# A change to a kernel

A Trainium2 kernel in raw Bass. Each change is traced through the code before it is run; then its result is given, and at the end why.

## The inputs

From the reference program:

~~~python
D_MODEL = 1024
BATCH = 1
SEQ = 512
DEPTH = 1
CHUNK = 64
N_META = 16
EPS = 1e-6
POOL_WIDTH = 512
POOL_GROUPS = 4
POOL_GROUP_DIM = POOL_WIDTH // POOL_GROUPS
POOL_WINDOWS = (2, 4, 8, 16)
GLA_HEADS = 4
GLA_DK = 64
GLA_DV = 128
GLA_KEY = GLA_HEADS * GLA_DK
GLA_VAL = GLA_HEADS * GLA_DV
GLA_GATE_RANK = 16
GLA_TAU = 16.0
D_FF = 4 * D_MODEL
IN_SIZES = (POOL_WIDTH, GLA_KEY, GLA_KEY, GLA_VAL, GLA_VAL, GLA_GATE_RANK, D_MODEL, D_MODEL)
N_IN = sum(IN_SIZES)
IN_SPLITS = [int(s) for s in np.cumsum(IN_SIZES)[:-1]]
MEM_LEN = 256
D_MIX = D_MODEL
D_RWKV = D_MIX // 2
D_CONV = D_MIX - D_RWKV
RWKV_HEAD = 64
RWKV_HEADS = D_RWKV // RWKV_HEAD
CONV_WIDTH = 31
DECAY_LORA = 64
AAA_LORA = 64
MV_LORA = 32
GATE_LORA = 128
XA_HEADS = 4
XA_HEAD_DIM = D_MODEL // XA_HEADS
D_FF_2 = -(-8 * D_MODEL // (3 * 256)) * 256
RMS_EPS = 1e-6
LN_EPS = 1e-5
GN_EPS = 64e-5
DECAY_SCALE = math.exp(-0.5)
N_RWKV_COLS = 3 * D_RWKV + DECAY_LORA + AAA_LORA + GATE_LORA
def setup_inputs(seed=0):
    out = dict(first_inputs(seed))
    for name, value in second_inputs(seed + 1).items():
        if name != "x":
            out[name + "_2"] = value
    return out
def setup_inputs(seed=0):
    import zlib
    import numpy as np
    out = dict(_drawn_inputs(seed))
    spreads = {}
    factors = {'b_gate': 3.307, 'gla_norm': 2.672, 'conv_ln_b_2': 4.667, 'k_k_2': 5.777, 'lnx_b_2': 5.768}
    for name, (base, spread) in spreads.items():
        noise = np.random.default_rng([zlib.crc32(name.encode()), seed]).standard_normal(out[name].shape)
        drawn = base * np.exp(spread * noise) if base else spread * noise
        out[name] = __import__('jax').numpy.asarray(drawn.astype(out[name].dtype))
    for name, factor in factors.items():
        out[name] = (out[name] * factor).astype(out[name].dtype)
    return out
~~~

## The kernel

This version passes the check below. Parts that the changes do not touch are left out, as marked.

~~~python
import concourse.bass as bass
from concourse import mybir
from contextlib import ExitStack
import math
P = 128
UNIT = 2048
DECAY = math.exp(-0.5)
CSH = 26
LAST = {1: 30, 2: 30, 3: 30 - CSH}
PFIRST = 3
LAG = 1
VECS = [("norm_mix", 8), ("pool_scale", 4), ("b_gate", 2), ("gla_norm", 4), ("norm_ffn", 8), ("norm_final", 8),
# ... lines 13 to 39 left out
    def t(tag, w, r0, nk, cols, width=128, kind="T"):
        u.append((tag, w, r0, nk, tuple(cols), width, kind))
    def pair(tag, w, c0, n, nk=8, r0=0):
        for i in range(n):
            t(tag, w, r0, nk, (c0 + 256 * i, c0 + 256 * i + 128))
# ... lines 45 to 66 left out
    for half, tag in enumerate(("wa", "wb")):
# ... lines 68 to 75 left out
        nt = 8 if g < 2 else 6
# ... lines 77 to 82 left out
UNITS = unit_list()
# ... lines 84 to 86 left out
    def up(self, sem, key, by=1):
        self.total[sem] = self.total.get(sem, 0) + by
        self.value[key] = (sem, self.total[sem])
        return self.handle(sem), by
# ... lines 91 to 105 left out
    def wait_ge(self, *keys):
        for key in keys:
            if key is None or self.value is None:
                continue
            sem, n = self.value[key]
            if n > self.seen.get(sem, 0):
                self.seen[sem] = n
                self.raw.wait_ge(self.book.handle(sem), n)
    def up(self, *key):
        stage = key[1] if key[0] == "mm" else key[0]
        return self.book.up(self.letter + "_" + stage.split(".")[0], key)
    def landed(self, sem, *key):
        return self.book.up("d_" + sem, key, 16)
    def mm(self, out_, l, x, start=True, stop=True):
        return self.raw.matmul(out_, l, x, start=start, stop=stop)
    def tr(self, out_, in_, idn):
        return self.raw.transpose(out_, in_, idn)
    def act(self, out_, in_, fn, scale=1.0, bias=0.0):
        return self.raw.activation(out_, in_, fn, bias=bias, scale=scale)
    def cp(self, out_, in_, scale=1.0):
        return self.raw.activation(out_, in_, mybir.ActivationFunctionType.Copy, scale=scale)
    def tt(self, out_, a, b, o):
        return self.raw.tensor_tensor(out_, a, b, o)
# ... lines 129 to 132 left out
    def stt(self, out_, a, s, b, o1, o2):
        return self.raw.scalar_tensor_tensor(out=out_, in0=a, scalar=s, in1=b, op0=o1, op1=o2)
    def dma(self, dst, src):
        return self.raw.dma_start(dst, src)
class Plan:
    def __init__(self):
        self.steps, self.bank, self.before = [], {}, {}
        self.pools = {"D": [0, 1, 2], "M": [3, 4, 5, 6, 7]}
        self.user = {}
        self.done = set()
        self.bgs, self.pace, self.rate, self.weight = [], {}, 1, {}
        self.unit, self.loaded, self.cut = 0, set(), set()
# ... lines 145 to 147 left out
    def put(self, *step):
        self.steps.append(step)
    def take(self, pool, *key):
        b = self.pools[pool].pop(0)
        self.bank[key], self.before[key] = b, self.user.get(b)
        self.user[b] = key
    def rel(self, pool, *key):
        self.pools[pool].append(self.bank[key])
# ... lines 156 to 173 left out
    def load(self, n):
        if n < len(UNITS) and n not in self.loaded:
            self.loaded.add(n)
            self.put("load", n)
    def split(self, n):
        if n < len(UNITS) and n not in self.cut:
            self.cut.add(n)
            self.put("split", n)
    def next_unit(self, tag):
        n = self.unit
        self.unit += 1
        assert UNITS[n][0] == tag, (UNITS[n], tag)
        self.load(n)
        self.load(n + 1)
        self.split(n)
        self.split(n + 1)
        self.load(n + 2)
        return n
    def tile(self, n, j, i, meta=False):
        tag = UNITS[n][0]
        self.take("D", "t." + tag, i)
        if meta:
            self.take("D", "t." + tag + "_m", i)
        self.put("mm", n, j, i, 0)
        self.step(mid=True)
        self.put("mm", n, j, i, 1)
        if meta:
            self.put("mmm", n, j, i)
        self.put("ev." + tag, i)
        self.rel("D", "t." + tag, i)
        if meta:
            self.rel("D", "t." + tag + "_m", i)
        self.step()
# ... lines 207 to 213 left out
    def pair(self, n, i0, meta=False):
        tag = UNITS[n][0]
        for j in range(2):
            self.take("D", "t." + tag, i0 + j)
        for k in range(UNITS[n][3]):
            self.put("ko", n, i0, k)
        if meta:
            for j in range(2):
                self.take("M", "t." + tag + "_m", i0 + j)
                self.put("mmm", n, j, i0 + j)
    def pair_end(self, n, i0, meta=False):
        tag = UNITS[n][0]
        for j in range(2):
            self.put("ev." + tag, i0 + j)
            if meta:
                self.rel("M", "t." + tag + "_m", i0 + j)
            self.rel("D", "t." + tag, i0 + j)
            self.step()
    def cols(self, name, pool="D"):
        self.take(pool, name + ".c")
        self.put("cols", name)
        self.rel(pool, name + ".c")
    def spread(self, name, pool="D"):
        self.take(pool, name + ".s")
        self.put("spread", name)
        self.rel(pool, name + ".s")
def schedule():
    pl = Plan()
    put, mark, has = pl.put, pl.mark, pl.has
# ... lines 243 to 319 left out
    pl.pair(n, 0, meta=True)
# ... lines 321 to 324 left out
    pl.pair_end(n, 0, meta=True)
# ... lines 326 to 333 left out
        pl.tile(n, j, j, meta=True)
    n = pl.next_unit("lr")
    pl.tile(n, 0, 0, meta=True)
# ... lines 337 to 340 left out
    for uu in range(2):
# ... lines 342 to 351 left out
    pl.rate = 2
    for uu in range(2):
# ... lines 354 to 357 left out
        for uu in range(cnt):
# ... lines 359 to 364 left out
    for uu in range(2):
# ... lines 366 to 368 left out
    for uu in range(4):
# ... lines 370 to 374 left out
        for uu in range(4):
# ... lines 376 to 385 left out
        for uu in range(4):
# ... lines 387 to 451 left out
    pl.pace[cv1], pl.pace[cv2] = 4, 3
    pl.weight[cv1], pl.weight[cv2] = 2, 2
    pl.rate = 2
    def lag():
        for _ in range(LAG):
# ... lines 457 to 585 left out
    pl.pace[prep] = 3
    pl.begin(prep, bg_head(0, 0), bg_head(0, 1), bg_head(1, 0), bg_head(1, 1), bg_fin())
    due = None
    for uu in range(1, 7):
# ... lines 590 to 619 left out
    pl.rate = 2
# ... lines 621 to 626 left out
        for uu in range(2):
# ... lines 628 to 646 left out
    pl.pools["M"].append(pl.pools["D"].pop(0))
    pl.begin(bg_out())
# ... lines 649 to 660 stand in the diff
    n = pl.next_unit("wb")
# ... lines 662 to 668 left out
    pl.cols("o2.rs")
    pl.spread("o2.rs")
# ... lines 671 to 677 stand in the diff
        n = pl.next_unit("km")
        for j in range(2):
            pl.tile(n, j, 2 * uu + j)
    for uu in range(4):
# ... lines 682 to 711 left out
    pl.pace[bga] = 3
# ... lines 713 to 721 left out
    pl.rate = 1
    for uu in range(1, 4):
        n = pl.next_unit("wq")
        for j in range(2):
# ... lines 726 to 730 left out
            put("ev.wq", i)
            mark("q", i)
# ... lines 733 to 767 stand in the diff
    f32, f32r, u8 = mybir.dt.float32, mybir.dt.float32r, mybir.dt.uint8
    ALU, ACT = mybir.AluOpType, mybir.ActivationFunctionType
    MUL, ADD, SUB, MAX, MIN, POW = ALU.mult, ALU.add, ALU.subtract, ALU.max, ALU.min, ALU.pow
    pl = schedule()
    ctx = ExitStack()
    with ctx:
# ... lines 774 to 778 left out
        V = sb("vecs_sb", [P, NV + 34])
        C = sb("cf_sb", [P, NCF])
        U = sb("cu_sb", [P, NCU], u8)
        mh = sb("mh", [P, 8, 16])
# ... lines 783 to 811 left out
        def F(s, n=512):
            return ZF[:, s * 512:s * 512 + n]
        def R(s, n=512):
            return ZR[:, s * 512:s * 512 + n]
        def vec(name, i=0):
            c = vcol(name) + i
            return V[:, c:c + 1]
        def mat(name):
            i = MATS.index(name)
            return C[:, i * 128:(i + 1) * 128]
# ... lines 822 to 836 left out
        def c64(x):
# ... lines 838 to 847 stand in the diff
        lrs, vmeta, gup_sb, khm = F(70, 528)[0:16, :], F(33)[0:16, :], F(72)[0:16, 0:256], F(72)[0:16, 256:512]
        ACC, TMP, RSTD, TMP2 = F(66), F(67), F(68), F(69)
# ... lines 850 to 855 left out
        ov = out.rearrange("(k p) t -> p k t", p=P)
        YS = [F(8 + i) for i in range(8)]
# ... lines 858 to 876 left out
        ZC = [ZF[:, 47 * 512 + 542 * i:47 * 512 + 542 * (i + 1)] for i in range(4)]
# ... lines 878 to 884 left out
        AC = [F(48 + i) for i in range(8)]
# ... lines 886 to 892 left out
        def mem_hl(k):
            ks = slice((k % 2) * 256, (k % 2) * 256 + 256)
            return R(32 + k // 2)[:, ks], R([36, 37, 40, 41][k // 2])[:, ks]
        def pr_ap(h, tt):
# ... lines 897 to 904 stand in the diff
            z = hp % 3
# ... lines 906 to 916 left out
        STAT = {
# ... lines 918 to 921 left out
            "mid.b": (ACC, [TMP, TMP2], 512, 128, "ones1024", 28, 0.0, RSTD),
            "conv.n": (F(58), [F(45), F(46)], 512, 128, "ones512", 52, 1e-5, F(51)),
# ... lines 924 to 939 stand in the diff
            return max(1, STAT[s][2] // 128)
        def tn_of(s):
            c = STAT[s][5]
            return tn[0:STAT[s][3], c:c + nt_of(s)]
# ... lines 944 to 950 stand in the diff
        def used(n):
# ... lines 952 to 955 left out
            if tag in ("v", "vm"):
# ... lines 957 to 963 stand in the diff
                return R(34 + k), R(39 + k), ("in.mx", k)
            if tag == "go":
                return R(62 + k), R(29 + k), ("in.os", k)
            if tag == "wo":
                return R(8 + k), R(16 + k), ("in.m", k)
            if tag == "f1":
                return R(24 + k), R(32 + k), ("ffn.u", k)
            if tag == "f2":
                return R(40 + k), R(48 + k), ("ffn.h", i // 8 * 8 + k)
            if tag in ("cv", "p"):
                return R(8 + k), R(16 + k), ("mid.x", k)
            if tag == "wa":
                return (*cat_hl(k), ("cat", k))
            if tag == "wb":
                return R(RO[k]), R(KS[k]), ("fin.out", k)
# ... lines 979 to 989 stand in the diff
        prep_done = lambda hp: [("prep.P", hp), ("prep.t", hp, 2)]
# ... lines 991 to 996 left out
        def run(e, table):
            for what, *a in pl.steps:
# ... lines 999 to 1013 stand in the diff
                tag, nk = UNITS[n][0], UNITS[n][3]
                K = ("t." + tag, i)
                if half == 0:
# ... lines 1017 to 1022 stand in the diff
                for k in range(8):
                    dense(n, j, ps(*K), k, (muh[:, k, :], mul_[:, k, :], ("in.ms", k)), 16, K)
            def kt(n, j, i, k):
# ... lines 1026 to 1029 left out
            def ko(n, i0, k):
# ... lines 1031 to 1036 left out
            def rows(n, i, name):
# ... lines 1038 to 1042 left out
                for k in range(8):
                    rh, rl = WH[n % 2][:, k * 256:k * 256 + 256], WL[n % 2][:, k * 256:k * 256 + 256]
                    if name == "m":
                        xh, xl, key = muh[:, k, :], mul_[:, k, :], ("in.ms", k)
                    else:
                        xh, xl, key = operand(UNITS[n][0], i, k)
                        xh, xl = xh[:, t0:t0 + w], xl[:, t0:t0 + w]
                    e.wait_ge(("w.lo", n, k // 4), key)
                    e.mm(b[0:w, 0:256], xh, rh, start=(k == 0), stop=False)
                    e.mm(b[0:w, 0:256], xh, rl, start=False, stop=False)
# ... lines 1053 to 1063 stand in the diff
                b, o = ps(s + ".s"), tn_of(s)
                e.wait_ge(freed(s + ".s"), (s + ".rt",))
                for i in range(nt_of(s)):
                    t = e.mm(b[:, i * 128:i * 128 + n], o[:, i:i + 1].to_broadcast([n, 128]), ident[0:n, 0:n])
                t.then_inc(*e.up("mm", s + ".s"))
            def gla_gate(i, h):
                n0, n1, _, _ = gate_parts(i, h)
# ... lines 1071 to 1131 left out
                e.mm(ps("in.mx", g)[:, :], pmx[:, g * 128:(g + 1) * 128], F(43 + g)).then_inc(*e.up("mm", "in.mx", g))
# ... lines 1133 to 1141 left out
                e.mm(ps("prep.w", hp)[:, :], wau_sb[0:64, hs], F(36)[0:64, :]).then_inc(*e.up("mm", "prep.w", hp))
                e.wait_ge(freed("prep.a", hp))
                e.mm(ps("prep.a", hp)[:, :], wau_sb[64:128, hs], F(36)[64:128, :]).then_inc(*e.up("mm", "prep.a", hp))
# ... lines 1145 to 1161 left out
                halves(ps("prep.n", hp), TC, blk2).then_inc(*e.up("mm", "prep.n", hp))
            def prep_kn(hp):
                e.wait_ge(freed("prep.kn", hp), ("prep.pw", hp))
                per_head(ps("prep.kn", hp), tn[:, 36:44]).then_inc(*e.up("mm", "prep.kn", hp))
# ... lines 1166 to 1169 left out
                turn(ps("prep.vt", hp), F(VS[hp])).then_inc(*e.up("mm", "prep.vt", hp))
            def prep_turn(hp, c):
                e.wait_ge(freed("prep.t", hp, c), ("prep." + ("nB", "K", "P")[c], hp))
                turn(ps("prep.t", hp, c), (nB, F(KS[hp]), Pp)[c]).then_inc(*e.up("mm", "prep.t", hp, c))
# ... lines 1174 to 1197 left out
                turn8(ps("head.ta", hp, hh), head_bufs(hp, hh)[0]).then_inc(*e.up("mm", "head.ta", hp, hh))
# ... lines 1199 to 1201 left out
                turn8(ps(*K), head_bufs(hp, hh)[2]).then_inc(*e.up("mm", *K))
# ... lines 1203 to 1227 left out
            def fin_y1(hp):
# ... lines 1229 to 1232 left out
                for a, rows_, _, bl in CHUNKS:
                    for hh in range(2):
                        _, _, _, _, _, _, QT, GH = head_bufs(hp, hh)
# ... lines 1236 to 1298 left out
                halves(ps("fin.var", hp), ND, blk2).then_inc(*e.up("mm", "fin.var", hp))
            def fin_rs(hp):
                e.wait_ge(freed("fin.rs", hp), ("fin.pw", hp))
                per_head(ps("fin.rs", hp), tn[:, 44:52]).then_inc(*e.up("mm", "fin.rs", hp))
# ... lines 1303 to 1306 left out
            def att_score(h, tt):
# ... lines 1308 to 1319 left out
            def att_out(g, d):
                b = ps("att.o", g, d)
                e.wait_ge(freed("att.o", g, d), ("att.t", g, 1), ("t.vm", pl.base["vm"][3], 1))
                for mt in range(2):
                    t = e.mm(b[:, :], vm_ap[mt][g][:, d * 128:(d + 1) * 128], F(28 + 2 * (g % 2) + mt),
# ... lines 1325 to 1331 stand in the diff
                "prep.turn": prep_turn, "head.a": head_a, "head.pk": head_pk, "head.rt": head_rt, "head.qt": head_qt,
# ... lines 1333 to 1337 left out
        def scalar(e):
            def squares(s, n, src, scale=1.0):
                acc, tmps = STAT[s][0], STAT[s][1]
                if n - len(tmps) >= 1:
                    e.wait_ge((s + ".acc", n - len(tmps)))
                dst = acc if n == 0 else tmps[n % len(tmps)]
                e.act(dst, src, ACT.Square, scale=scale).then_inc(*e.up(s + ".sq", n))
            def split(n):
                for c, (a, b) in enumerate(cut_list(n)):
                    e.wait_ge(("w.in", n), used(n - 2))
                    e.cp(WH[n % 2][:, a:b], raw[n % 2][:, a:b]).then_inc(*e.up("w.hi", n, c))
# ... lines 1349 to 1351 left out
            def ms(k):
                e.wait_ge(("in.mh",))
                e.cp(muh[:, k, :], mh[:, k, :], scale=vec("norm_mix", k)).then_inc(*e.up("in.msh", k))
            def sq_in(k):
                squares("in.rs", k, F(k))
# ... lines 1357 to 1362 stand in the diff
                n0, n1, xx, _ = gate_parts(i, h)
                e.wait_ge(("mm", "gla.g", i, h), ("in.U",))
                e.act(xx, ps("gla.g", i, h)[:, 0:n1 - n0], ACT.Abs, bias=vec("b_gate", i)).then_inc(*e.up("gla.ab", i, h))
# ... lines 1366 to 1422 left out
            def ev_ga(i):
                T = (TMP, TMP2)[i % 2]
# ... lines 1425 to 1460 left out
            def ev_cv(idx):
                i, j = idx // 2, idx % 2
                if j:
                    T = F(56 + i % 2)
# ... lines 1465 to 1475 left out
            def conv_scale(i):
                T = F(56 + i % 2)
# ... lines 1478 to 1519 left out
            def prep_turn(hp, c):
                nBt, Kt, _, Pt, _ = prep_bufs(hp)
# ... lines 1522 to 1553 left out
            def ev_wb(i):
                e.wait_ge(("t.wb", i))
                squares("o2.rs", i, YS[i])
            def mem_x(k):
# ... lines 1558 to 1570 stand in the diff
                e.raw.activation(pr_ap(h, tt), ps("att.s", h, tt)[:, 0:256], ACT.Exp, bias=sm[:, c:c + 1], scale=1.0,
                                 accum_out=sm[:, c + 1:c + 2]).then_inc(*e.up("att.s", h, tt))
            def att_turn(g, mt):
                e.wait_ge(("mm", "att.t", g, mt), ("mm", "att.o", g - 2, 1) if g >= 2 else None)
                e.cp(F(28 + 2 * (g % 2) + mt), ps("att.t", g, mt)[:, :]).then_inc(*e.up("att.t", g, mt))
            def att_out(g, d):
# ... lines 1577 to 1586 stand in the diff
                if j == 0:
                    e.wait_ge(("t.gu", idx), ("swi.h", q - 2) if q >= 2 else None)
# ... lines 1589 to 1592 left out
            def ev_dn(i):
                q = i % 8
                if i < 8:
                    e.wait_ge(("mm", "t.dn", i), ("mm", "t.xo", 7))
# ... lines 1597 to 1603 stand in the diff
                "gla.turnm": gla_turnm, "gla.state0": gla_state0, "gla.out": gla_out, "gla.sq": gla_sq, "mix": mix,
# ... lines 1605 to 1607 left out
                "prep.decay": prep_decay, "prep.kk": prep_kk, "prep.v": prep_v, "prep.scale": prep_scale, "prep.shift": prep_shift,
# ... lines 1609 to 1615 stand in the diff
                e.wait_ge(of)
                e.tt(dst, src, rb(hi), SUB).then_inc(*e.up(*key))
            def lo_scaled(key, dst, src, s, hi, *of):
                e.wait_ge(of)
                e.stt(dst, src, s, rb(hi), MUL, SUB).then_inc(*e.up(*key))
            def split(n):
                for c, (a, b) in enumerate(cut_list(n)):
                    lo(("w.lo", n, c), WL[n % 2][:, a:b], raw[n % 2][:, a:b], WH[n % 2][:, a:b], "w.hi", n, c)
# ... lines 1624 to 1627 left out
            def cols(s):
                e.wait_ge(("mm", s + ".c"))
                e.ts(tn_of(s), ps(s + ".c")[0:STAT[s][3], 0:nt_of(s)], STAT[s][6], ADD).then_inc(*e.up(s + ".c"))
# ... lines 1631 to 1645 left out
            def ev_v(n, i):
                uu = n - pl.base["v"][0]
# ... lines 1648 to 1879 left out
            def head_a(hp, hh):
                AT, _, Z, _, _, _, _, _ = head_bufs(hp, hh)
# ... lines 1882 to 1898 left out
            def head_z(hp, hh, lv):
                K, Z = ("head.z", hp, hh, lv), head_bufs(hp, hh)[2]
# ... lines 1901 to 1954 left out
            def ev_vm(n, mt):
                uu = n - pl.base["vm"][0]
# ... lines 1957 to 1975 stand in the diff
                nm, ss = sm[:, c:c + 1], sm[:, c + 1:c + 2]
                e.wait_ge(("mm", "att.s", h, tt), ("mm", "att.t", h - 2, 1) if h >= 2 else None)
                e.raw.tensor_reduce(nm, ps("att.s", h, tt)[:, 0:256], mybir.AxisListType.X, MAX,
                                    negate=True).then_inc(*e.up("att.mx", h, tt))
# ... lines 1980 to 1983 left out
            def att_out(g, d):
                hi, low = o_hl(2 * g + d)
                lo(("att.o", g, d), low, ps("att.o", g, d)[:, :], hi, "att.oh", g, d)
# ... lines 1987 to 2005 stand in the diff
                "gla.zero": gla_zero, "gla.decay": gla_decay, "gla.score": gla_score, "gla.ends": gla_ends,
# ... lines 2007 to 2013 left out
# ... lines 2014 to 2024 stand in the diff
            def power(o, key, *of):
                e.wait_ge(of, ("in.cf",))
                e.tt(o, o, minus_half(o.shape[0], o.shape[1]), POW).then_inc(*e.up(key[0], *key[1:]))
            def cols(s):
                if s != "mid.b":
                    power(tn_of(s), (s + ".rt",), s + ".c")
# ... lines 2031 to 2058 left out
            def tap_g(i, tap, t0):
                dst = CP if i else CO[0]
                c = vcol("conv_w_2") + tap * 4 + i
                if tap == t0:
                    src, w_ = ZC[i][:, tap:tap + 512], V[:, c:c + 1]
# ... lines 2064 to 2077 left out
            def ev_wb(i):
# ... lines 2079 to 2093 stand in the diff
                if j == 0:
                    e.wait_ge(("swi.s", q))
                    e.tt(T, T, T2, MUL).then_inc(*e.up("swi.a", q))
                else:
                    e.wait_ge(("t.gu", idx), ("swi.a", q))
                    e.tt(T, T, T2, MUL).then_inc(*e.up("swi.b", q))
                    e.wait_ge(("swi.hh", q), ("swi.b", q))
# ... lines 2101 to 2116 stand in the diff
                sz = unit_size(UNITS[n])
                o = sum(unit_size(u) for u in UNITS[:n]) * P
                if n >= 2:
                    e.wait_ge(("w.lo", n - 2, len(cut_list(n - 2)) - 1))
                e.dma(raw[n % 2][:, 0:sz],
                      wstream[o:o + P * sz].rearrange("(p n) -> p n", n=sz)).then_inc(*e.landed(f"w{n % 2}", "w.in", n))
# ... lines 2123 to 2144 left out
            def x2r():
                e.wait_ge(("mid.x2o", 7), ("fin.out", 3), ("mm", "fin.y", 3))
                for i in range(8):
                    e.dma(F(i), x2v[:, i, :]).then_inc(*e.landed(f"x{i}", "o2.xd", i))
            def mem_in():
# ... lines 2150 to 2162 stand in the diff
        value = book.value
# ... lines 2164 to 2166 left out
        def _(eng):
            sync(Eng(eng, "s", book, value))
        @block.tensor
        def _(eng):
            tensor(Eng(eng, "p", book, value))
        @block.scalar
        def _(eng):
            scalar(Eng(eng, "a", book, value))
        @block.vector
        def _(eng):
            vector(Eng(eng, "v", book, value))
        @block.gpsimd
        def _(eng):
# ... lines 2180 to 2182 left out
    I = {k: np.asarray(v) for k, v in inputs.items()}
    flat = []
    for tag, w, r0, nk, cols, width, kind in unit_list():
# ... lines 2186 to 2205 left out
    M, H = {}, {"le": s % 64 <= t, "lt": s % 64 < t, "eq": s % 64 == t}
# ... lines 2207 to 2249 left out
~~~

## The check

Each version is built for the chip and then run in the instruction-level simulator with its race detector on. The run must end, and the outputs must be finite and agree with the reference within bounds. A version can fail by a data race, a semaphore race, a deadlock, NaN or inf, wrong values, a read of memory that it has not written, or a refusal by the build. The simulator fills memory that was never written with NaN and refuses most reads of bytes that still belong to an earlier tile.

## Change 1, to the kernel above

~~~diff
--- before.py
+++ after.py
@@ -649,12 +649,12 @@
     pl.drain()
     pl.pools["D"].append(pl.pools["M"].pop(0))
     put("x2r")
-    def bg_res(name, mine):
+    def bg_res():
         for i in range(8):
-            put("res.add", name, i)
-            mine or (yield)
-            put("res.split", name, i)
-            mine or (yield)
+            put("res.add", i)
+            yield
+            put("res.split", i)
+            yield
     for j in range(4):
         put("ev.wb", j)
         pl.rel("D" if j < 2 else "M", "t.wb", j)
@@ -671,7 +671,7 @@
     pl.cols("mem.rs")
     pl.spread("mem.rs")
     pl.pair_end(n, 0)
-    bgr = bg_res("o2", False)
+    bgr = bg_res()
     pl.begin(bgr)
     pl.pace[bgr] = 1
     for uu in range(1, 4):
@@ -733,35 +733,100 @@
             pl.rel("D", "t.wq", i)
             pl.step()
     pl.drain()
-    for uu in range(4):
+    pl.pools["D"] += pl.pools["M"]
+    pl.pools["M"] = []
+    for uu in range(2):
         n = pl.next_unit("xo")
         for j in range(2):
             pl.tile(n, j, 2 * uu + j)
-    pl.cols("xo.rs")
-    pl.spread("xo.rs")
-    for _ in bg_res("xo", True):
-        pass
+    def last_units(tag, i0, nk, weave):
+        two = [pl.next_unit(tag), pl.unit]
+        pl.unit += 1
+        stat = {"xo": "xo.rs", "dn": "end.rs"}[tag]
+        for i in range(i0, i0 + 4):
+            pl.take("D", "t." + tag, i)
+        def part(q, h, k0=0, k1=nk):
+            put("mh", two[q // 2], q % 2, i0 + q, h, k0, k1)
+            if k1 == nk:
+                put("evh." + tag, i0 + q, h)
+                if h:
+                    pl.rel("D", "t." + tag, i0 + q)
+        for q in range(4):
+            part(q, 0)
+        part(0, 1, 0, 2)
+        pl.cols(stat + "0")
+        part(0, 1, 2)
+        pl.take("D", stat + "0.s")
+        put("spread", stat + "0")
+        for q in range(4):
+            if q:
+                part(q, 1)
+            weave(q)
+        return two
+    def rows_(name, h, *ks):
+        for k in ks:
+            if k < 8:
+                put(name + ".a", k, h)
+            if k > 0:
+                put(name + ".b", k - 1, h)
+    def weave_xo(q):
+        nx = pl.unit
+        rows_("xr", 0, *[(0, 1), (2,), (3, 4), (5,)][q])
+        if q in (1, 3):
+            pl.load(nx + q // 2)
+            pl.split(nx + q // 2)
+    last_units("xo", 4, 8, weave_xo)
+    gu0 = pl.unit
+    pl.unit += 2
+    pl.load(gu0 + 2)
+    def gu_half(u, h, *ks):
+        for k in ks:
+            put("koh", gu0 + u, 2 * u, k, h)
+    for j in range(2):
+        pl.take("D", "t.gu", j)
+    gu_half(0, 0, 0, 1)
+    pl.cols("xo.rs1")
+    rows_("xr", 0, 6, 7, 8)
+    pl.rel("D", "xo.rs0.s")
+    gu_half(0, 0, 2, 3, 4, 5)
+    pl.take("D", "xo.rs1.s")
+    put("spread", "xo.rs1")
+    gu_half(0, 0, 6, 7)
+    for j in range(2):
+        pl.take("D", "t.gu", 2 + j)
+    rows_("xr", 1, 0, 1, 2)
+    gu_half(1, 0, 0, 1, 2, 3)
+    pl.cols("x4.rs0")
+    rows_("xr", 1, 3, 4, 5, 6, 7, 8)
+    pl.rel("D", "xo.rs1.s")
+    gu_half(1, 0, 4, 5, 6, 7)
+    pl.spread("x4.rs0")
+    gu_half(0, 1, *range(8))
+    pl.split(gu0 + 2)
+    gu_half(1, 1, 0, 1, 2, 3)
+    pl.cols("x4.rs1")
+    gu_half(1, 1, 4, 5, 6, 7)
+    pl.spread("x4.rs1")
+    for i in range(4):
+        put("ev.gu", i)
+        pl.rel("D", "t.gu", i)
+    def weave_end(q):
+        rows_("end", 0, *[(0, 1, 2), (3, 4, 5), (6, 7, 8), ()][q])
     for g in range(3):
         nt = 8 if g < 2 else 6
-        for i in range(nt):
+        for i in range(2 if g == 0 else 0, nt):
             n = pl.next_unit("gu")
-            i0 = 2 * (8 * g + i)
-            if g == 0 and i == 0:
-                pl.pair(n, i0)
-                pl.cols("x4.rs")
-                pl.spread("x4.rs")
-                pl.pair_end(n, i0)
-                continue
             for j in range(2):
-                pl.tile(n, j, i0 + j)
-        for uu in range(4):
+                pl.tile(n, j, 2 * (8 * g + i) + j)
+        for uu in range(4 if g < 2 else 2):
             n = pl.next_unit("dn")
             for j in range(2):
                 pl.tile(n, j, 8 * g + 2 * uu + j)
-    pl.cols("end.rs")
-    pl.spread("end.rs")
-    for i in range(8):
-        put("end", i)
+    last_units("dn", 20, 6, weave_end)
+    pl.cols("end.rs1")
+    pl.take("D", "end.rs1.s")
+    put("spread", "end.rs1")
+    rows_("end", 1, *range(9))
     put("over")
     return pl
 def program(nc, wstream, vecs, cf, cu, xT, metaT, memT, pmix, gup, wau, gupg, out, x2s):
@@ -838,10 +903,14 @@
             return x.rearrange("p (a b) -> p a b", b=64)
         def ps(*key):
             return banks[pl.bank[key]]
+        def half(x, h):
+            return x[:, 256 * h:256 * h + 256]
         def freed(*key):
             k = pl.before[key]
             if k and k[0] in ("fin.y1", "fin.yc"):
                 return k[0:2]
+            if k and k[0] in DIRECT:
+                return DIRECT[k[0]]
             return k
         RS528 = U[:, RS0:RS0 + 528]
         RS512 = U[:, RS0 + 528:NCU]
@@ -897,8 +966,10 @@
             return F(24 + 2 * (h % 2) + tt // 2)[:, (tt % 2) * 256:(tt % 2) * 256 + 256]
         def o_hl(i):
             return R(32 + i), R(40 + i if i < 7 else 63)
-        def res_hl(name, i):
-            return R(16 + i), R([52, 53, 54, 55, 56, 57, 61, 62][i] if name == "o2" else 24 + i)
+        def res_hl(i):
+            return R(16 + i), R([52, 53, 54, 55, 56, 57, 61, 62][i])
+        def xr_hl(i):
+            return R(16 + i), R(24 + i)
         def cat_hl(i):
             return R(CS[i]), R(47 + i)
         def prep_bufs(hp):
@@ -924,16 +995,19 @@
             "o2.rs": (F(63), [F(65), F(67)], 512, 128, "ones1024", 0, 1e-6, RSTD),
             "mem.rs": (F(39)[:, 0:256], [F(39)[:, 256:512]], 256, 128, "ones1024", 8, 1e-6, MR),
             "x3.rs": (F(66), [F(67), F(69)], 512, 128, "ones1024", 4, 1e-6, RSTD),
-            "xo.rs": (F(64), [F(65), F(66)], 512, 128, "ones1024", 12, 1e-6, RSTD),
-            "x4.rs": (F(67), [F(69), F(63)], 512, 128, "ones1024", 16, 1e-6, RSTD),
-            "end.rs": (F(60), [F(61), F(62)], 512, 128, "ones1024", 56, 1e-6, RSTD),
         }
+        for s_, a_, t_, c_ in (("xo.rs", 64, (65, 66), 12), ("x4.rs", 67, (69, 61), 16), ("end.rs", 60, (61, 62), 56)):
+            for h_ in range(2):
+                STAT[s_ + str(h_)] = (half(F(a_), h_), [half(F(x), h_) for x in t_], 256, 128, "ones1024",
+                                      c_ + 2 * h_, 1e-6, half(RSTD, h_))
+        LATE = [s_ + str(h_) for s_ in ("xo.rs", "x4.rs", "end.rs") for h_ in range(2)]
+        DIRECT = {f"{s_}{h_}.s": (key, 7, h_) for s_, key in (("xo.rs", "xr.a"), ("end.rs", "end.a")) for h_ in range(2)}
         for h_ in range(4):
             STAT[f"gla.n{h_}"] = (F(59), [], 512, 128, "ones128", 8 + 4 * h_, 1e-6, F(60))
         BEFORE_SPREAD = {
             "mid.a": [("mm", "t.f2", 31)], "o2.rs": [("p.w", 13), ("mm", "t.wb", 7)], "mem.rs": [("mm", "t.wb", 7)],
-            "x3.rs": [("res.a", "o2", 7)], "xo.rs": [("t.wq", 7)], "x4.rs": [("res.a", "xo", 7)], "ffn.rs": [("t.gb", 7)],
-            "mid.b": [("t.f1", 31)], "end.rs": [("t.gu", 43)], "conv.n": [("conv.j",)],
+            "x3.rs": [("res.a", 7)], "x4.rs0": [("t.wq", 7)], "x4.rs1": [("t.wq", 7)], "ffn.rs": [("t.gb", 7)],
+            "mid.b": [("t.f1", 31)], "conv.n": [("conv.j",)],
             **{f"gla.n{h}": [("gla.y", h - 1)] if h else [] for h in range(4)},
         }
         def nt_of(s):
@@ -944,7 +1018,7 @@
         def acc_end(s):
             if s.startswith("gla.n"):
                 return (s + ".sq", 0)
-            return (s + ".acc", 7 if s != "conv.n" else 3)
+            return (s + ".acc", 3 if s == "conv.n" else 6 if s in LATE else 7)
         def cut_list(n):
             sz = unit_size(UNITS[n])
             return [(0, sz)] if sz <= 1024 else [(0, 1024), (1024, sz)]
@@ -957,7 +1031,7 @@
                 return ("mm", "t." + tag, n, 4 if tag == "v" else 1)
             i = 4 * i + 3 if tag in ("po", "go", "wa", "wb") else 0 if tag == "lr" else 2 * i + 1
             return ("mm", "t." + tag + ("_m" if tag in ("a", "k", "lr") else ""), i)
-        def operand(tag, i, k):
+        def operand(tag, i, k, h=1):
             if tag in ("a", "k", "lr", "q", "v", "r", "ga", "gb"):
                 return R(8 + k), R(16 + k), ("in.x", k)
             if tag == "po":
@@ -979,11 +1053,11 @@
             if tag in ("km", "vm"):
                 return (*mem_hl(k), ("mem.x", k))
             if tag == "wq":
-                return (*res_hl("o2", k), ("res.x", "o2", k))
+                return (*res_hl(k), ("res.x", k))
             if tag == "xo":
                 return (*o_hl(k), ("att.o", k // 2, k % 2))
             if tag == "gu":
-                return (*res_hl("xo", k), ("res.x", "xo", k))
+                return (*xr_hl(k), ("xr.x", k, h))
             return R(32 + k), R(40 + k), ("swi.h", i // 8 * 8 + k)
         def p_key(f):
             return ("p.t12",) if f == 12 else ("p.t13",) if f == 13 else ("p.w", P_ORDER.index(f))
@@ -999,15 +1073,16 @@
                 if what in table:
                     table[what](*a)
         def tensor(e):
-            def dense(n, j, b, k, x, N, done=None):
+            def dense(n, j, b, k, x, N, done=None, c0=0):
                 _, _, _, nk, _, w, _ = UNITS[n]
+                b = b[0:w, c0:c0 + N]
                 c = (j * nk + k) * w
                 lh, ll = WH[n % 2][:, c:c + w], WL[n % 2][:, c:c + w]
                 xh, xl, key = x
                 e.wait_ge(("w.lo", n, min(c // 1024, len(cut_list(n)) - 1)), key)
-                e.mm(b[0:w, 0:N], lh, xh, start=(k == 0), stop=False)
-                e.mm(b[0:w, 0:N], lh, xl, start=False, stop=False)
-                t = e.mm(b[0:w, 0:N], ll, xh, start=False, stop=(k == nk - 1))
+                e.mm(b, lh, xh, start=(k == 0), stop=False)
+                e.mm(b, lh, xl, start=False, stop=False)
+                t = e.mm(b, ll, xh, start=False, stop=(k == nk - 1))
                 if done and k == nk - 1:
                     t.then_inc(*e.up("mm", *done))
             def mm(n, j, i, half):
@@ -1017,6 +1092,21 @@
                     e.wait_ge(freed(*K))
                 for k in range(nk // 2) if half == 0 else range(nk // 2, nk):
                     dense(n, j, ps(*K), k, operand(tag, i, k), 256 if tag == "km" else 512, K)
+            def part(n, j, i, k, h):
+                tag = UNITS[n][0]
+                K = ("t." + tag, i)
+                if k == 0 and h == 0:
+                    e.wait_ge(freed(*K))
+                if k == 0 and h == 1 and tag != "gu":
+                    e.wait_ge((K[0] + ".0", i))
+                xh, xl, key = operand(tag, i, k, h)
+                dense(n, j, ps(*K), k, (half(xh, h), half(xl, h), key), 256, K if h else (K[0] + ".0", i), 256 * h)
+            def mh(n, j, i, h, k0, k1):
+                for k in range(k0, k1):
+                    part(n, j, i, k, h)
+            def koh(n, i0, k, h):
+                for j in range(2):
+                    part(n, j, i0 + j, k, h)
             def mmm(n, j, i):
                 K = ("t." + UNITS[n][0] + "_m", i)
                 e.wait_ge(freed(*K))
@@ -1053,11 +1143,16 @@
                     t = e.mm(b[0:w, 0:256], xl, rh, start=False, stop=(k == 7))
                 t.then_inc(*e.up("mm", *K))
             def cols(s):
-                acc, _, _, rows_, m, _, _, _ = STAT[s]
+                acc, tmps, _, rows_, m, _, _, _ = STAT[s]
                 b = ps(s + ".c")
                 e.wait_ge(freed(s + ".c"), acc_end(s), ("in.cf",))
+                if s in LATE:
+                    e.wait_ge((s + ".sq", 7))
                 for i in range(nt_of(s)):
-                    t = e.mm(b[0:rows_, i:i + 1], acc[:, i * 128:i * 128 + rows_], mat(m)[:, 0:1])
+                    c = slice(i * 128, i * 128 + rows_)
+                    t = e.mm(b[0:rows_, i:i + 1], acc[:, c], mat(m)[:, 0:1], stop=s not in LATE)
+                    if s in LATE:
+                        t = e.mm(b[0:rows_, i:i + 1], tmps[7 % len(tmps)][:, c], mat(m)[:, 0:1], start=False)
                 t.then_inc(*e.up("mm", s + ".c"))
             def spread(s):
                 n = STAT[s][3]
@@ -1325,7 +1420,7 @@
                              start=(mt == 0), stop=(mt == 1))
                 t.then_inc(*e.up("mm", "att.o", g, d))
             run(e, {
-                "mm": mm, "mmm": mmm, "kt": kt, "ko": ko, "rows": rows, "cols": cols, "spread": spread, "gla.gate": gla_gate,
+                "mm": mm, "mmm": mmm, "kt": kt, "ko": ko, "mh": mh, "koh": koh, "rows": rows, "cols": cols, "spread": spread, "gla.gate": gla_gate,
                 "gla.score": gla_score, "gla.turn": gla_turn, "gla.turnm": gla_turnm, "gla.state0": gla_state0,
                 "gla.state": gla_state, "gla.out": gla_out, "mix": mix, "conv.mean": conv_mean,
                 "prep.gates": prep_gates, "prep.norm": prep_norm, "prep.kn": prep_kn, "prep.vmm": prep_vmm,
@@ -1357,6 +1452,8 @@
                 squares("in.rm", k, mh[:, k, :])
             def spread(s):
                 acc, _, _, n, _, _, _, dst = STAT[s]
+                if s + ".s" in DIRECT:
+                    return
                 e.wait_ge(("mm", s + ".s"), *BEFORE_SPREAD.get(s, []))
                 e.cp(dst, ps(s + ".s")[:, 0:(nt_of(s) - 1) * 128 + n]).then_inc(*e.up(s + ".s"))
             def gla_gate(i, h):
@@ -1558,13 +1655,16 @@
                 e.wait_ge(("mem.in",))
                 e.cp(mem_hl(k)[0], mem_src(k), scale=vec("mem_norm_g_2", k)).then_inc(*e.up("mem.h", k))
                 squares("mem.rs", k, mem_src(k))
-            def res_add(name, i):
-                e.wait_ge(("res.b", name, i))
-                squares("x3.rs" if name == "o2" else "x4.rs", i, F(i))
-            def res_split(name, i):
-                e.wait_ge(("res.b", name, i), ("mm", "t.wb", 7) if name == "o2" else ("mm", "t.xo", 7))
-                g = 2 if name == "o2" else 4
-                e.cp(res_hl(name, i)[0], F(i), scale=vec("norm_gains_2", 8 * g + i)).then_inc(*e.up("res.h", name, i))
+            def res_add(i):
+                e.wait_ge(("res.b", i))
+                squares("x3.rs", i, F(i))
+            def res_split(i):
+                e.wait_ge(("res.b", i), ("mm", "t.wb", 7))
+                e.cp(res_hl(i)[0], F(i), scale=vec("norm_gains_2", 16 + i)).then_inc(*e.up("res.h", i))
+            def xr_a(k, h):
+                e.wait_ge(("xr.s", k, h), ("mm", "t.xo.0", 7))
+                e.cp(half(xr_hl(k)[0], h), half(F(k), h), scale=vec("norm_gains_2", 32 + k)).then_inc(*e.up("xr.h", k, h))
+                squares(f"x4.rs{h}", k, half(F(k), h))
             def att_score(h, tt):
                 c = 16 * (h % 2) + 4 * tt
                 e.wait_ge(("att.mx", h, tt), ("mm", "t.wb", 7))
@@ -1577,10 +1677,15 @@
                 e.wait_ge(("mm", "att.o", g, d), ("mm", "mem.rs.c"))
                 e.cp(o_hl(2 * g + d)[0], ps("att.o", g, d)[:, :]).then_inc(*e.up("att.oh", g, d))
             def ev_xo(i):
-                e.wait_ge(("mm", "t.xo", i))
+                e.wait_ge(("mm", "t.xo", i), ("mm", "x3.rs.c"))
+                for h in range(2):
+                    squares(f"xo.rs{h}", i, half(ps("t.xo", i), h))
                 e.cp(YS[i], ps("t.xo", i)[:, :]).then_inc(*e.up("t.xo", i))
-                e.wait_ge(("t.xo", i), ("mm", "x3.rs.c"))
-                squares("xo.rs", i, YS[i])
+            def evh_xo(i, h):
+                K = ("t.xo" if h else "t.xo.0", i)
+                e.wait_ge(("mm", *K))
+                squares(f"xo.rs{h}", i, half(ps("t.xo", i), h))
+                e.cp(half(YS[i], h), half(ps("t.xo", i), h)).then_inc(*e.up(*K))
             def ev_gu(idx):
                 q, j = idx // 2, idx % 2
                 T, T2 = F(56 + q % 2), F(58 + q % 2)
@@ -1597,7 +1702,11 @@
                     e.cp(AC[q], ps("t.dn", i)[:, :]).then_inc(*e.up("t.dn", i))
                 if i >= 16:
                     e.wait_ge(("t.dn", i))
-                    squares("end.rs", q, AC[q])
+                    for h in range(2):
+                        squares(f"end.rs{h}", q, half(AC[q], h))
+            def evh_dn(i, h):
+                e.wait_ge(("t.dn" if h else "t.dn.0", i))
+                squares(f"end.rs{h}", i % 8, half(AC[i % 8], h))
             run(e, {
                 "split": split, "xs": xs, "ms": ms, "sq.in": sq_in, "spread": spread, "gla.gate": gla_gate,
                 "gla.log": gla_log, "gla.decay": gla_decay, "gla.ends": gla_ends, "gla.turn": gla_turn,
@@ -1609,7 +1718,7 @@
                 "prep.turn": prep_turn, "head.ta": head_ta, "head.tz": head_tz, "head.px": head_px, "head.gh": head_gh,
                 "fin.yc": fin_yc, "fin.mu": fin_mu, "fin.g": fin_g, "cat": cat, "ev.wa": ev_wa, "ev.wb": ev_wb, "mem.x": mem_x,
                 "res.add": res_add, "res.split": res_split, "att.score": att_score, "att.turn": att_turn,
-                "att.out": att_out, "ev.xo": ev_xo, "ev.gu": ev_gu, "ev.dn": ev_dn,
+                "att.out": att_out, "evh.xo": evh_xo, "xr.a": xr_a, "evh.dn": evh_dn, "ev.xo": ev_xo, "ev.gu": ev_gu, "ev.dn": ev_dn,
             })
         def vector(e):
             def lo(key, dst, src, hi, *of):
@@ -1957,19 +2066,27 @@
                 e.wait_ge(("mm", "t.vm", n, mt), ("mem.rs.rt",))
                 e.ts(vm_ap[mt][uu], ps("t.vm", n, mt)[:, 0:256], tn_of("mem.rs")[:, mt:mt + 1],
                      MUL).then_inc(*e.up("t.vm", n, mt))
-            def res_add(name, i):
-                src, g = ("t.wb", 1) if name == "o2" else ("t.xo", 3)
-                e.wait_ge((name + ".rs.s",), (src, i), (name + ".rs.sq", i))
-                e.stt(YS[i], YS[i], vec("norm_gains_2", 8 * g + i), RSTD, MUL, MUL).then_inc(*e.up("res.a", name, i))
+            def res_add(i):
+                e.wait_ge(("o2.rs.s",), ("t.wb", i), ("o2.rs.sq", i))
+                e.stt(YS[i], YS[i], vec("norm_gains_2", 8 + i), RSTD, MUL, MUL).then_inc(*e.up("res.a", i))
                 if i % 2 == 0:
-                    e.wait_ge(("res.a", name, i), ("o2.xd", i))
-                    e.tt(F(i), F(i), YS[i], ADD).then_inc(*e.up("res.b", name, i))
-            def res_split(name, i):
-                g = 2 if name == "o2" else 4
-                hi, low = res_hl(name, i)
-                lo_scaled(("res.x", name, i), low, F(i), vec("norm_gains_2", 8 * g + i), hi, "res.h", name, i)
+                    e.wait_ge(("res.a", i), ("o2.xd", i))
+                    e.tt(F(i), F(i), YS[i], ADD).then_inc(*e.up("res.b", i))
+            def res_split(i):
+                hi, low = res_hl(i)
+                lo_scaled(("res.x", i), low, F(i), vec("norm_gains_2", 16 + i), hi, "res.h", i)
+            def xr_a(k, h):
+                y = half(YS[k], h)
+                e.wait_ge(("mm", f"xo.rs{h}.s"), ("t.xo" if h or k < 4 else "t.xo.0", k))
+                e.stt(y, y, vec("norm_gains_2", 24 + k), half(ps(f"xo.rs{h}.s"), 0), MUL, MUL).then_inc(*e.up("xr.a", k, h))
+                if k % 2 == 0:
+                    e.wait_ge(("xr.a", k, h), ("o2.xd", k))
+                    e.tt(half(F(k), h), half(F(k), h), y, ADD).then_inc(*e.up("xr.s", k, h))
+            def xr_b(k, h):
+                hi, low = xr_hl(k)
+                lo_scaled(("xr.x", k, h), half(low, h), half(F(k), h), vec("norm_gains_2", 32 + k), half(hi, h), "xr.h", k, h)
             def ev_wq(i):
-                e.wait_ge(("mm", "t.wq", i), ("x3.rs.s",), ("res.b", "o2", i))
+                e.wait_ge(("mm", "t.wq", i), ("x3.rs.s",), ("res.b", i))
                 e.stt(YS[i], ps("t.wq", i)[:, :], 1.0 / 16, RSTD, MUL, MUL).then_inc(*e.up("t.wq", i))
             def att_score(h, tt):
                 c = 16 * (h % 2) + 4 * tt
@@ -1987,19 +2104,25 @@
             def ev_gu(idx):
                 q, j = idx // 2, idx % 2
                 T = F(56 + q % 2) if j == 0 else F(58 + q % 2)
-                e.wait_ge(("mm", "t.gu", idx), ("x4.rs.s",))
+                e.wait_ge(("mm", "t.gu", idx), ("x4.rs0.s",), ("x4.rs1.s",))
                 e.wait_ge(("swi.a", q) if j else ("swi.h", q - 2) if q >= 2 else None)
                 e.tt(T, ps("t.gu", idx)[:, :], RSTD, MUL).then_inc(*e.up("t.gu", idx))
             def ev_dn(i):
                 if i >= 8:
                     e.wait_ge(("mm", "t.dn", i), ("t.dn", i - 8))
                     e.tt(AC[i % 8], AC[i % 8], ps("t.dn", i)[:, :], ADD).then_inc(*e.up("t.dn", i))
-            def end(i):
-                e.wait_ge(("end.rs.s",), ("end.rs.sq", i), ("t.dn", 16 + i))
-                e.stt(AC[i], AC[i], vec("norm_gains_2", 40 + i), RSTD, MUL, MUL).then_inc(*e.up("end.a", i))
+            def evh_dn(i, h):
+                K, y = ("t.dn" if h else "t.dn.0", i), half(AC[i % 8], h)
+                e.wait_ge(("mm", *K), ("t.dn", i - 8))
+                e.tt(y, y, half(ps("t.dn", i), h), ADD).then_inc(*e.up(*K))
+            def end_a(i, h):
+                y = half(AC[i], h)
+                e.wait_ge(("mm", f"end.rs{h}.s"), (f"end.rs{h}.sq", i), ("t.dn" if h or i < 4 else "t.dn.0", 16 + i))
+                e.stt(y, y, vec("norm_gains_2", 40 + i), half(ps(f"end.rs{h}.s"), 0), MUL, MUL).then_inc(*e.up("end.a", i, h))
+            def end_b(i, h):
                 if i % 2 == 0:
-                    e.wait_ge(("end.a", i), ("res.b", "xo", i), ("res.h", "xo", i), ("x4.rs.sq", i))
-                    e.tt(F(i), F(i), AC[i], ADD).then_inc(*e.up("end.b", i))
+                    e.wait_ge(("end.a", i, h), ("xr.s", i, 1), ("xr.h", i, 1), ("x4.rs1.sq", i))
+                    e.tt(half(F(i), h), half(F(i), h), half(AC[i], h), ADD).then_inc(*e.up("end.b", i, h))
             run(e, {
                 "split": split, "xs": xs, "ms": ms, "cols": cols, "ev.a": ev_a, "ev.k": ev_k, "ev.lr": ev_lr,
                 "ev.q": ev_q, "ev.v": ev_v, "cu": cu_, "pool": pool, "gla.gate": gla_gate, "gla.scan": gla_scan,
@@ -2014,11 +2137,12 @@
                 "head.z": head_z, "fin.y1": fin_y1, "fin.m": fin_m, "fin.n": fin_n, "fin.s0": fin_s0, "fin.s": fin_s,
                 "fin.y": fin_y, "fin.var": fin_var, "fin.rs": fin_rs, "fin.g": fin_g, "cat": cat, "ev.wb": ev_wb, "mem.x": mem_x,
                 "ev.km": ev_km, "ev.vm": ev_vm, "res.add": res_add, "res.split": res_split, "ev.wq": ev_wq,
-                "att.score": att_score, "att.out": att_out, "ev.gu": ev_gu, "ev.dn": ev_dn, "end": end,
+                "att.score": att_score, "att.out": att_out, "xr.a": xr_a, "xr.b": xr_b, "ev.gu": ev_gu, "ev.dn": ev_dn,
+                "evh.dn": evh_dn, "end.a": end_a, "end.b": end_b,
             })
         def gpsimd(e):
             def add_squares(s, n):
-                if n:
+                if n and not (n == 7 and s in LATE):
                     acc, tmps = STAT[s][0], STAT[s][1]
                     e.wait_ge((s + ".sq", n), (s + ".acc", n - 1) if n > 1 else (s + ".sq", 0))
                     e.tt(acc, acc, tmps[n % len(tmps)], ADD).then_inc(*e.up(s + ".acc", n))
@@ -2079,15 +2203,21 @@
                 add_squares("o2.rs", i)
             def mem_x(k):
                 add_squares("mem.rs", k)
-            def res_add(name, i):
+            def res_add(i):
                 if i % 2:
-                    e.wait_ge(("res.a", name, i), ("o2.xd", i))
-                    if name == "xo":
-                        e.wait_ge(("res.x", "o2", i))
-                    e.tt(F(i), F(i), YS[i], ADD).then_inc(*e.up("res.b", name, i))
-                add_squares("x3.rs" if name == "o2" else "x4.rs", i)
+                    e.wait_ge(("res.a", i), ("o2.xd", i))
+                    e.tt(F(i), F(i), YS[i], ADD).then_inc(*e.up("res.b", i))
+                add_squares("x3.rs", i)
             def ev_xo(i):
-                add_squares("xo.rs", i)
+                for h in range(2):
+                    add_squares(f"xo.rs{h}", i)
+            def evh_xo(i, h):
+                add_squares(f"xo.rs{h}", i)
+            def xr_a(k, h):
+                if k % 2:
+                    e.wait_ge(("xr.a", k, h), ("res.x", k), ("x3.rs.sq", k))
+                    e.tt(half(F(k), h), half(F(k), h), half(YS[k], h), ADD).then_inc(*e.up("xr.s", k, h))
+                add_squares(f"x4.rs{h}", k)
             def ev_gu(idx):
                 q, j = idx // 2, idx % 2
                 T, T2 = F(56 + q % 2), F(58 + q % 2)
@@ -2101,16 +2231,20 @@
                     e.tt(R(40 + q % 8), T, rb(R(32 + q % 8)), SUB).then_inc(*e.up("swi.h", q))
             def ev_dn(i):
                 if i >= 16:
-                    add_squares("end.rs", i % 8)
-            def end(i):
+                    for h in range(2):
+                        add_squares(f"end.rs{h}", i % 8)
+            def evh_dn(i, h):
+                add_squares(f"end.rs{h}", i % 8)
+            def end_b(i, h):
                 if i % 2:
-                    e.wait_ge(("end.a", i), ("res.h", "xo", i), ("res.x", "xo", i), ("x4.rs.sq", i))
-                    e.tt(F(i), F(i), AC[i], ADD).then_inc(*e.up("end.b", i))
+                    e.wait_ge(("end.a", i, h), ("xr.h", i, 1), ("xr.x", i, 1), ("x4.rs1.sq", i))
+                    e.tt(half(F(i), h), half(F(i), h), half(AC[i], h), ADD).then_inc(*e.up("end.b", i, h))
             run(e, {
                 "cols": cols, "sq.in": sq_in, "gla.decay": gla_decay, "ev.r": ev_r, "ev.ga": ev_ga, "ev.go": ev_go,
                 "ev.wo": ev_wo, "ev.f1": ev_f1, "ev.f2": ev_f2, "midb": midb, "tap.g": tap_g, "conv.sq": conv_sq,
                 "prep.norm": prep_norm, "fin.var": fin_var, "ev.wb": ev_wb, "mem.x": mem_x,
-                "res.add": res_add, "ev.xo": ev_xo, "ev.gu": ev_gu, "ev.dn": ev_dn, "end": end,
+                "res.add": res_add, "ev.xo": ev_xo, "evh.xo": evh_xo, "xr.a": xr_a, "ev.gu": ev_gu, "ev.dn": ev_dn,
+                "evh.dn": evh_dn, "end.b": end_b,
             })
         def sync(e):
             def load(n):
@@ -2150,13 +2284,13 @@
                 e.wait_ge(("fin.out", 3), ("mm", "fin.y", 3))
                 e.dma(mraw.rearrange("p (k t) -> p k t", t=256),
                       memT.rearrange("(k p) t -> p k t", p=P)).then_inc(*e.landed("mem", "mem.in"))
-            def end(i):
-                e.wait_ge(("end.b", i))
-                e.dma(ov[:, i, :], F(i)).then_inc(*e.landed("out", "end.out", i))
+            def end_b(i, h):
+                e.wait_ge(("end.b", i, h))
+                e.dma(half(ov[:, i, :], h), half(F(i), h)).then_inc(*e.landed("out", "end.out", i, h))
             def over():
-                e.wait_ge(("end.out", 7))
+                e.wait_ge(("end.out", 7, 1))
             run(e, {"load": load, "pro": pro, "ev.go": ev_go, "x2": x2, "pset": pset, "x2r": x2r, "mem.in": mem_in,
-                    "end": end, "over": over})
+                    "end.b": end_b, "over": over})
         book = Book(None)
         for letter, engine in (("p", tensor), ("a", scalar), ("v", vector), ("g", gpsimd), ("s", sync)):
             engine(Eng(Dry(), letter, book, None))
~~~

### Trace

1. The diff, hunk by hunk.
- `bg_res` loses `name` and `mine`; keys become `("res.a", i)`.
- Schedule tail: pool M joins D (8 banks). `xo` tiles 4 to 7, `gu` tiles 0 to 3 and `dn` tiles 20 to 23 run in 256-column halves.
- `half`, `DIRECT` in `freed`, `xr_hl`.
- STAT: `xo.rs`, `x4.rs`, `end.rs` split per half; `x4.rs` temporaries become `F(69)`, `F(61)`; `LATE`; `BEFORE_SPREAD`; `acc_end`; `operand(..., h)`.
- tensor: `dense(c0)`, `part`, `mh`, `koh`, a second matmul in `cols`.
- scalar: `spread` skips `DIRECT`; `xr_a`, `ev_xo`, `evh_xo`, `evh_dn`.
- vector: `xr_a`, `xr_b`, `evh_dn`, `end_a`, `end_b`.
- gpsimd and sync: the same steps per half; 16 output DMAs.

2. Units. In `last_units("xo")`, units n and n+1 sit in both `WH` buffers. `next_unit(n)` loads up to n+2 and splits n+1. `weave_xo` splits n+2 at q=1 and n+3 at q=3. `split` waits `used(n - 2)`, which is `("mm","t.xo",5)` and then 7, both put by `part(q, 1)` before `weave(q)`. `load(n+3)` needs `("w.lo", n+1)`, already put. `split(gu0 + 2)` follows `gu_half(0, 1, ...)`, which raises `("mm","t.gu",1)`. `next_unit` for gu0+2 then splits gu0+3 behind `("mm","t.gu",3)`. No weights are overwritten early.

3. Bank count. Eight free; 4 tiles leave 4. `cols` takes one and returns it. One release gives 5, `xo.rs0.s` leaves 4, and three releases give 7. `t.gu` 0 and 1 leave 5, and the release of `xo.rs0.s` gives 6. `xo.rs1.s` leaves 5 and `t.gu` 2 and 3 leave 3. The pool never runs empty. A bank last used by a `DIRECT` spread is freed by `("xr.a", 7, h)`, and `rows_` puts k=7 before the `rel`.

4. Written-bits. The Trainium skill, "PSUM — Partial Sum Buffer", states that a first matmul clears the bits of the whole bank but not the data. Half 1's `start=(k == 0)` comes after half 0's group in that bank has ended, so half 0's sums stay readable. For `koh`, j=0 and j=1 use separate banks. In `cols`, column i gets a start matmul and then its `start=False` partner before column i+1 begins. The sums are complete.

5. Does half 1's matmul collide with the reader of half 0? `part` waits `(K[0] + ".0", i)` for `xo` and `dn`. In `evh_xo` that key is raised by the final `e.cp`, after the square. In vector `evh_dn` it is raised by the only PSUM reader. For `gu` nobody reads until `("mm","t.gu",idx)`, raised at h=1, k=7. This closes.

6. `LATE` sums. Squares 1 to 6 are added by gpsimd, and `acc_end` gives 6. Square 7 lands in `tmps[1]` after `(s + ".acc", 5)`, and `cols` waits `(s + ".sq", 7)`. For `xo.rs0`, squares 0 to 3 come from `ev_xo` and 4 to 7 from `evh_xo`. The `tn` columns are 12 to 15, 16 to 19 and 56 to 59, the same ranges as before.

7. Writes into `R(16+k)` and `R(24+k)`. Scalar `xr_a` waits `("mm","t.xo.0",7)`, issued after every `wq` and attention matmul. The same PSUM page states that matmuls complete in program order. Operands of `xo` are `R(32..46)` and `R(63)`, which are disjoint from these. Vector `xr_b` follows through `xr.h`.

8. Vector `xr_a` dropped the `.sq` wait on `YS`. The squares now read PSUM, so `YS[k]` has only the `e.cp` as writer, covered by `"t.xo" if h or k < 4 else "t.xo.0"`. One PSUM input per `stt` is legal. Even k adds into `F(k)` with no wait on `("x3.rs.sq", k)`. The chain `xr.a` ← `mm xo.rs0.s` ← `rt` ← `cols` ← `xo.rs0.sq 7` ← `("mm","x3.rs.c")` in `ev_xo` ← `x3.rs.acc 7` orders it.

9. New temporary `F(61)` for `x4.rs`. `res_hl(6)` has `R(61)`, read by `wq` matmuls that precede `t.xo.0`. Whether `ZF` and `ZR` alias is in lines left out; the wait in step 7 covers either case. `end.rs` writes `F(61)` only after `("t.dn", 16+)`, later than `mm x4.rs1.c` on TensorE. `ev_gu` uses `F(56..59)`, which is disjoint. `x4.rs` writes `F(67)` and `F(69)` after `x3.rs.c`, ordered as in step 8.

10. `RSTD` halves. Scalar `spread("x4.rs0")` waits `("t.wq", 7)`, the last reader, since `xo.rs` no longer uses `RSTD`. `ev_gu` waits both `.s` keys, put before `ev.gu`.

11. Deadlock check at `end`. `rows_("end", 0, 0,1,2)` at q=0 waits `mm end.rs0.s`, which needs vector `cols` and gpsimd `power`, both put earlier. It also needs `end.rs0.sq` up to 7, the last four from `evh.dn` h=0, also earlier. With nk=6, `part(0,1,0,2)` and `part(0,1,2)` cover k=0 to 5; the default `k1=nk` binds 6. The k values 0 to 8 yield `.a` 0 to 7 and `.b` 0 to 7. Every wait points backward in the step list.

12. Counts per semaphore. `up` uses `stage.split(".")[0]`, so `xr.*` share one semaphore per engine. `xr.s` is raised by vector for even k and gpsimd for odd k, each on its own engine's counter. Keys are unique: `("t.xo.0", i)` on scalar, `("mm","t.xo.0",i)` on tensor. The new semaphores are only `a_xr`, `v_xr`, `g_xr`.

13. Output DMAs. All 16 share `d_out`. The only printed wait is `("end.out", 7, 1)`, the last one put, value 256, the full total. No partial count is awaited. The DMA of `half(F(i), 0)` runs beside writes to half 1, which are other bytes.

14. `end_b` write into `F(i)` halves. Earlier readers are `xr.h`, `xr.x` and `x4.rs.sq`, awaited at h=1. The h=0 readers precede these on the same counters. Even i omits `xr.x`, a vector read, but `("end.a", i, h)` is a later vector instruction that it waits on.

15. `DIRECT` banks at the end. Only VectorE reads `ps("end.rs0.s")`, and it is never released. Scalar `evh_dn` reads SBUF `AC` only. The bank for `end.rs1.s` is freed by `("t.dn", i)` or a `.c` key, both vector reads. `end_a` writes `half(AC[i], 0)` after its square, and `evh_dn` h=1 touches the other half.

16. First `xo.rs` square into `F(64)`, `F(65)`, `F(66)`. `ev_xo` now waits `("mm","x3.rs.c")` first, so `F(66)`, the `x3.rs` sum, is consumed. Scalar reads of a PSUM bank end with the `e.cp` that frees it.

17. Weighing. No wait was found missing, no cycle, no empty pool, and no broken accumulation. The riskiest new access is the half-1 matmul into a bank whose half 0 is being read, closed by `e.wait_ge((K[0] + ".0", i))`. The residual risk is a race on a slot whose other users sit in lines left out. The forecast is a pass.

Verdict before the run: it passes the check (chance of passing: 72 in 100).

### Result

The version passed the check. It also gave the right result on a Trainium2 chip.

## Why change 1 passed

A near version failed with a data race:

~~~text
PsumBankConflict: PSUM bank conflict (core 0): PE WRITE(ps7) and the earlier Activation READ(ps7) both use PSUM bank 7, partitions 0-31, and nothing orders them: the earlier instruction is Activation instruction #741 and engine PE is only synchronized with Activation instructions through #739.
Prior Instruction I-11855 : ACT Activation out=[dt.float32@zf8_set+2048:[[8192, 128], [1, 256]]] in=[dt.float32@ps7_set:[[512, 128], [1, 256]], 0, 1, 0] func=ActivationFunctionType.Copy  update:S[a_t]++1
[cut]
~~~

From that version to this one:

~~~diff
--- before.py
+++ after.py
@@ -1098,4 +1098,6 @@
                 if k == 0 and h == 0:
                     e.wait_ge(freed(*K))
+                if k == 0 and h == 1 and tag != "gu":
+                    e.wait_ge((K[0] + ".0", i))
                 xh, xl, key = operand(tag, i, k, h)
                 dense(n, j, ps(*K), k, (half(xh, h), half(xl, h), key), 256, K if h else (K[0] + ".0", i), 256 * h)
~~~

The riskiest place is `part`: half 1 of an `xo` or `dn` tile is written into columns 256 to 511 of a bank while half 0, columns 0 to 255, may still be read. The deciding rule comes from the Trainium skill, "PSUM — Partial Sum Buffer": two engines on one bank and quadrant collide even at different addresses, with an error and wrong reads. The message applies the same rule.

The line that closes it is `e.wait_ge((K[0] + ".0", i))` at `k == 0 and h == 1`. For `xo` that key is raised by the `e.cp` in `evh_xo`, the last ScalarE read of half 0; for `dn` by the `e.tt` in vector `evh_dn`. `gu` needs none, since `ev_gu` waits on `("mm", "t.gu", idx)`, raised at the end of half 1.

The near version lacks this wait. Its message shows I-11855, a Copy of 256 columns out of ps7 that raises `a_t`, which fits `evh_xo(i, 0)`. TensorE was synchronised with Activation only through #739, while the copy is #741. The writer is likely `part(0, 1, 0, 2)` on tile 4. The `freed(*K)` wait runs only at `h == 0` and cannot cover it. The near version on a chip: not run.

The trace in hindsight. Step 5 decided it: it found the wait on `(K[0] + ".0", i)` and the reader behind each key, and step 17 named it the riskiest access.

Step 8 is false in "`YS[k]` has only the `e.cp` as writer": vector `ev_wq`, `res_add` and the `e.stt` of `xr_a` also write it. The `e.cp` is the last writer before `xr_a`, so the finding stands.

Three steps rested on left-out lines: step 2 (the tile index in `used`), step 3 (eight free banks) and step 13 (256 assumes no other use of `d_out`). Step 9 left the aliasing of `ZF` and `ZR` open. The pass settles step 17's doubt: the race detector found no race on slots used in left-out lines.

To carry over. When a change splits one PSUM bank into column halves with separate matmul groups, and the earlier half may be read before the end of the later half, check that the first matmul of the later half waits on the last ScalarE or VectorE read of the earlier half. Disjoint columns in the same bank and quadrant still collide.
